# A change to a kernel

A Trainium2 kernel in raw Bass. Each change is traced through the code before it is run; then its result is given, and at the end why.

## The inputs

From the reference program:

~~~python
D_MODEL = 1024
BATCH = 1
SEQ = 512
DEPTH = 1
CHUNK = 64
EPS = 1e-6
GMLP_BLOCK = 128
GMLP_GROUPS = 4
GMLP_GROUP_DIM = 128
GMLP_WIDTH = GMLP_GROUPS * GMLP_GROUP_DIM
HG_HEADS = 8
HG_DK = 128
HG_DV = D_MODEL // HG_HEADS
HG_WIDTH = HG_HEADS * HG_DK
HG_VWIDTH = HG_HEADS * HG_DV
N_BRANCH = 2
D_FF = 4 * D_MODEL
IN_SPLITS = (GMLP_WIDTH, GMLP_WIDTH, HG_WIDTH, HG_WIDTH, HG_VWIDTH, HG_VWIDTH, D_MODEL, D_MODEL)
IN_COLS = sum(IN_SPLITS)
DEPTH_2 = 2
N_EVEN = (DEPTH_2 + 1) // 2
N_ODD = DEPTH_2 // 2
D_FF_2 = 2816
N_MOD = 9
ATT_HEADS = 4
ATT_QK_DIM = 64
ATT_V_DIM = 2 * ATT_QK_DIM
QK_COLS = ATT_HEADS * 2 * ATT_QK_DIM
ATT_WIDTH = ATT_HEADS * ATT_V_DIM
Q_BLOCK = 128
POOL_WINDOWS = (2, 4, 8, 16)
POOL_GROUPS = len(POOL_WINDOWS)
POOL_WIDTH = D_MODEL // 2
POOL_GROUP_DIM = POOL_WIDTH // POOL_GROUPS
AB_IN_WIDTH = 2 * QK_COLS + ATT_WIDTH + POOL_WIDTH
MIX_WIDTH = ATT_WIDTH + POOL_WIDTH
CONV_WIDTH = D_MODEL
CONV_K = 3
_drawn_inputs = setup_inputs
def setup_inputs(seed=0):
    out = dict(first_inputs(seed))
    for name, value in second_inputs(seed + 1).items():
        if name != "x":
            out[name + "_2"] = value
    return out
def setup_inputs(seed=0):
    import zlib
    import numpy as np
    out = dict(_drawn_inputs(seed))
    spreads = {}
    factors = {'gmlp_ln_g': 2.988,
     'gmlp_ln_b': 7.623,
     'hg_norm_g': 2.676,
     'qk_norm_g_2': 8.0,
     'lambda_q1_2': 64.0,
     'lambda_k1_2': 200.0,
     'lambda_q2_2': 4.299,
     'lambda_k2_2': 2.82,
     'subln_g_2': 2.913}
    for name, (base, spread) in spreads.items():
        noise = np.random.default_rng([zlib.crc32(name.encode()), seed]).standard_normal(out[name].shape)
        drawn = base * np.exp(spread * noise) if base else spread * noise
        out[name] = __import__('jax').numpy.asarray(drawn.astype(out[name].dtype))
    for name, factor in factors.items():
        out[name] = (out[name] * factor).astype(out[name].dtype)
    return out
~~~

## The kernel

This version passes the check below. Parts that the changes do not touch are left out, as marked.

~~~python
from contextlib import ExitStack
import concourse.bass as bass
from concourse import mybir
F32 = mybir.dt.float32
F32R = mybir.dt.float32r
I32 = mybir.dt.int32
U8 = mybir.dt.uint8
ALU = mybir.AluOpType
ACT = mybir.ActivationFunctionType
AX = mybir.AxisListType
ds = bass.ds
P = 128
EPS = 1e-6
class Steps:
    def __init__(self, sem, names, reps=1, base=0):
        self.sem, self.names, self.base, self.per = sem, list(names), base, len(names)
        assert len(set(self.names)) == self.per
        self.end = base + reps * self.per
        self.place = {n: k for k, n in enumerate(self.names)}
        self.cursor = 0
    def one(self, name):
        assert self.names[self.cursor % self.per] == name, (name, self.names[self.cursor % self.per])
        self.cursor += 1
        return 1
    def after(self, name, i=0):
        k = self.base + self.place[name] + 1
        return k + i * self.per if isinstance(i, int) else i * self.per + k
    def before(self, i=0):
        return self.base + i * self.per if isinstance(i, int) else i * self.per + self.base
# ... lines 30 to 37 left out
):
    _, S, D = x.shape
    DK = D // P
    NT = S // P
    PAN = 2 * P
# ... lines 43 to 48 left out
    QUADS = DK // 2
    HALVES = [64, 32, 16, 8, 4, 2, 1]
    LV = len(HALVES)
    MODS = w_ada_2.shape[2] // P
# ... lines 53 to 84 left out
    with ctx:
# ... lines 86 to 94 left out
        def sem(name):
            return ctx.enter_context(nc.semaphore(name))
# ... lines 97 to 113 left out
        ident = sb("ident", [P, P], F32)
        causal = sb("causal", [P, P], F32)
        cols = sb("cols", [P, 112], F32)
        mod = sb("mod", [P, 2, MODS], F32)
        b_cols = sb("b_cols", [P, 2, MODS], F32)
# ... lines 119 to 140 left out
        x_in = ar("x_in", [P, NT, D], F32, 0)
        vec_rows = ar("vec_rows", [P, P], F32, 16)
        b_rows = ar("b_rows", [MODS, 2, P], F32, 17)
# ... lines 144 to 147 left out
        sq_mix = ar("sq_mix", [P, 2, QUADS, S], F32, 32)
# ... lines 149 to 157 left out
        def level_scores(v):
            if v == LV:
                return pm[:, 0:2, :].rearrange("p b (t n) -> p (b t) n", n=P)
            return pm[:, (v + 2) % 4, :].rearrange("p (t n) -> p t n", n=P // 2)
        def per_head(buf):
            return buf[:, :, :].rearrange("p a n -> p (a n)")[:, 0:2 * 768].rearrange("p (h n) -> p h n", h=2)
        eq = per_head(de)
        sc = per_head(ql)
        kd = nt[:, :, 0:384]
        plain_ssq, plain_rstd = ev[:, 1, 0:S], ev[:, 1, S:2 * S]
        gm_in = nt
        gu = ar("gu", [P, GW // P, S], F32, 48)
        gv = ar("gv", [P, NT, GW], F32, 56)
        gy = ar("gy", [P, GW // P, S], F32, 64)
        ws_t = ar("ws_t", [P, 4, P], F32, 72)
        bn = ar("bn", [P, NT, 6], F32, 74)
        mv = ar("mv", [P, NT, 2], F32, 75)
        ada_in = ar("ada_in", [P, 2, AQ], F32, 0)
        ada_acc = ar("ada_acc", [P, AQ], F32, 18)
        ada_tr = ar("ada_tr", [P, AQ], F32, 27)
        ada_red = ar("ada_red", [P, AQ // 32], F32, 36)
        quarter_cols = ar("quarter_cols", [P, 4, P], F32, 80)
        qk = ar("qk", [P, 8, S], F32, 0)
        vv = ar("vv", [P, NT, S], F32, 16)
        pu = ar("pu", [P, 4, S], F32, 24)
        pr = ar("pr", [P, 2, 2, S], F32, 32)
        wt = ar("wt", [P, 2, S], F32, 40)
        pool_m = ar("pool_m", [P, 4, P], F32, 44)
        lam_in = ar("lam_in", [P, 4, 64], F32, 46)
        lam_pr = ar("lam_pr", [P, 64], F32, 47)
        cv = ar("cv", [P, 2, S + 2], F32, 0)
        cy = ar("cy", [P, 2, S], F32, 6)
        po = ctx.enter_context(nc.psum_tensor("po", [P, 2, 2, S], F32))
        pm = ctx.enter_context(nc.psum_tensor("pm", [P, 4, S], F32))
        raw_landed = [sem("raw_landed0"), sem("raw_landed1")]
        hi_done = sem("weight_hi_act")
# ... lines 194 to 200 stand in the diff
        masks_ready = sem("masks_ready")
        ada_landed = [sem("ada_landed0"), sem("ada_landed1")]
        gm_landed = sem("gm_landed")
        at_landed = sem("at_landed")
        query_landed = [sem("query_landed0"), sem("query_landed1")]
        stored = [sem("stored0"), sem("stored1")]
        s_pre_pe, s_pre_dve, s_pre_act = sem("pre_pe"), sem("pre_dve"), sem("pre_act")
        s_pre_pool = sem("pre_pool")
        s_n_act, s_n_dve, s_n_pe = sem("norm_act"), sem("norm_dve"), sem("norm_pe")
        s_fin_dve = sem("final_norm_dve")
        s_tail_pe, s_tail_dve = sem("tail_half_pe"), sem("tail_half_dve")
        s_r_act, s_r_dve = sem("gates_act"), sem("gates_dve")
        s_h_act, s_h_dve, s_h_pe = sem("hg_act"), sem("hg_dve"), sem("hg_pe")
        s_g_act, s_g_dve, s_g_pe = sem("gm_act"), sem("gm_dve"), sem("gm_pe")
        s_m_act, s_m_dve = sem("mix_act"), sem("mix_dve")
        s_f_act, s_f_dve, s_ada = sem("ff_act"), sem("ff_dve"), sem("ada_dve")
        s_asum, s_mod_pe, s_mod = sem("ada_sums"), sem("modulation_pe"), sem("modulation_dve")
        s_mods = sem("mods")
        s_win = sem("windows_pool")
        s_w_act, s_w_dve = sem("ffn_act"), sem("ffn_dve")
# ... lines 221 to 230 stand in the diff
        rows = [nt[:, 0, :], nt[:, 1, :], ev[:, 0, 0:S], ev[:, 0, S:2 * S], ev[:, 1, 0:S], ev[:, 1, S:2 * S],
                hid[:, 0:S], hid[:, S:2 * S]]
        TAIL = ["ffn", "01", "02", "10", "11", "12"]
        H = [slice(0, S // 2), slice(S // 2, S)]
        tail_pe, tail_dve = Steps(s_tail_pe, TAIL), Steps(s_tail_dve, TAIL)
        norm_act, norm_dve, norm_pe = {}, {}, {}
# ... lines 237 to 243 stand in the diff
                ba = norm_act[name].end
                names = [f"t{k}{half}" for half in "ab" for k in range(DK)] + [f"lo{k}" for k in range(DK)]
                norm_dve[name] = Steps(s_n_dve, names, base=bd)
                bd = norm_dve[name].end
                norm_pe[name] = Steps(s_n_pe, ["suma", "sumb"], base=bp)
                bp = norm_pe[name].end
                continue
            if name in TAIL:
                names = [f"sq{k}" for k in range(DK - 1)] + ["sq7a", "lna", "rstda", "hi0a", "hi1a", "sq7b"]
                names += ["hi2a", "hi3a", "lnb", "hi4a", "rstdb", "hi5a", "hi6a", "hi7a"]
                names += [f"hi{k}b" for k in range(DK)]
                norm_act[name] = Steps(s_n_act, names, base=ba)
                ba = norm_act[name].end
                names = [f"add{k}" for k in range(DK - 1)] + [f"t{k}{half}" for half in "ab" for k in range(DK)]
                names += [f"lo{k}" for k in range(DK)]
                norm_dve[name] = Steps(s_n_dve, names, base=bd)
                bd = norm_dve[name].end
                norm_pe[name] = Steps(s_n_pe, ["suma", "sumb"], base=bp)
                bp = norm_pe[name].end
                continue
            names = [f"sq{k}" for k in range(DK)] + ["ln", "rstd"] + [f"hi{k}" for k in range(DK)]
            names += ["plain_ln", "plain_rstd"] if name == "00" else []
            norm_act[name] = Steps(s_n_act, names, base=ba)
            ba = norm_act[name].end
            names = [f"add{k}" for k in range(DK - 2)] + ["t0"]
            for k in range(1, DK):
                names += [f"t{k}", f"lo{k - 1}"]
            names += [f"lo{DK - 1}"]
            norm_dve[name] = Steps(s_n_dve, names, base=bd)
            bd = norm_dve[name].end
            norm_pe[name] = Steps(s_n_pe, ["sum"] + (["plain_sum"] if name == "00" else []), base=bp)
            bp = norm_pe[name].end
        fin_dve = Steps(s_fin_dve, ["sqg", "sqe", "sum6", "sum7"] + [f"p{k}" for k in range(DK)]
                        + [f"x{k}" for k in range(DK)])
        fr_act = Steps(s_r_act, ["e", "l", "eq", "lq", "rq", "k", "qc", "E0"], reps=PAIRS)
        fr_dve = Steps(s_r_dve, ["a", "lf", "t"] + [f"cum{j}" for j in range(2 * NT)]
# ... lines 280 to 352 left out
                    "rs30", "p30", "w30", "y2", "mx32", "rs31", "p31", "w31", "mx33", "rs32", "p32", "w32", "yl2",
                    "rs33", "p33", "w33"]
        names_p += ["ss3"]
        names_a += ["sqo3", "lno3", "rso3", "yh3"]
        names_d += ["y3", "yl3"]
        names = []
        for g, w in enumerate(WIN):
            for m in range(w.bit_length() - 1):
                names += [f"pa{g}{m}", f"pb{g}{m}"]
            names += [f"pd{g}", f"pm{g}", f"pf{g}"]
        win_pool = Steps(s_win, names)
        at_act, at_dve, at_pe = Steps(s_a_act, names_a), Steps(s_a_dve, names_d), Steps(s_a_pe, names_p)
        cv_act = Steps(s_c_act, ["hi"], reps=PAIRS)
        cv_dve = Steps(s_c_dve, ["z"] + [f"{n}{it}{b}" for it in range(PAIRS) for n in ("y0", "y1", "y2", "lo")
                                         for b in range(2) if not (n == "lo" and b)])
        out_pe = Steps(s_o_pe, ["t0", "t1", "t2", "h0", "t3a", "t3b"])
        out_dve = Steps(s_o_dve, ["e0", "e1", "x6", "e2", "x7a", "x7b", "e3b"])
        C_MIX, C_FFN, C_FINAL, C_NG, C_CONV, C_PS, C_C, C_SUB, C_HG, C_QG = 0, 8, 16, 24, 72, 96, 100, 108, 109, 110
        def norm_cols(name):
            plain = {"mix": C_MIX, "ffn": C_FFN}
            if name in plain:
                return cols[:, plain[name]:plain[name] + DK], zero8[:, :]
            if name == "00":
                return pair_gain[:, :], mod[:, 0, 0:DK]
            l, j = int(name[0]), int(name[1])
            return mgain[:, 3 * l + j, :], mod[:, l, 3 * j * DK:(3 * j + 1) * DK]
        AHEAD = [8, 12, 17, 22, 27, 32, 37, 42, 51, 55, 59]
        x_unit = {"ffn": U_OUT, "00": U_FF + 8 * FFG - 4,
                  "01": U_FFN[0, 0, len(GROUPS) - 1] + GROUPS[-1], "02": U_ABO,
                  "10": U_FFN[0, 1, len(GROUPS) - 1] + GROUPS[-1],
                  "11": U_FFN[1, 0, len(GROUPS) - 1] + GROUPS[-1], "12": U_CO}
        def taken(eng, un, banks=2):
            s = un % 2
            eng.wait_ge(out_taken[s], un - s + 2 + banks)
        def wait_x(eng, name, k):
            taken(eng, x_unit[name] + k // 2, k % 2 + 1)
# ... lines 389 to 398 stand in the diff
                kc = src.shape[1]
                dst = w_raw[:, slot, 0:kc * PAN].rearrange("p (k n) -> p k n", k=kc)
                sp.dma_start(dst, src).then_inc(raw_landed[slot], 16)
            def view(w):
                return w.rearrange("(k p) n -> p k n", p=P)
            win = view(w_in[0])
            for h, landed in enumerate((first_landed, raw_landed[0])):
                c = slice(h * DK // 2, (h + 1) * DK // 2)
                sp.dma_start(w_raw[:, 0, h * UNIT // 2:(h + 1) * UNIT // 2].rearrange("p (k n) -> p k n", k=DK // 2),
                             win[:, c, ZF:ZF + PAN]).then_inc(landed, 16)
            for k, o in enumerate((ZQ, ZO, ZI)):
                load((k + 1) % 2, 2 * k if k else None, win[:, :, o:o + PAN])
            with sp.Fori(1, PAIRS) as i:
                for k, o in enumerate((ZF, ZQ, ZO, ZI)):
                    load(k % 2, at(i, 8, 2 * (U_HG + k) - 2), win[:, :, ds(i * PAN + o, PAN)])
            for k, o in enumerate((ZU, ZU + PAN, ZV, ZV + PAN)):
                load(k % 2, 2 * (U_GM + k) - 2, win[:, :, o:o + PAN])
            wua, wub = view(w_up_a[0]), view(w_up_b[0])
            with sp.Fori(1, PAIRS + 1) as i:
                for k, (w, o) in enumerate(((win, GB), (wub, 0), (win, GA), (wua, 0))):
                    load(k % 2, at(i, 8, 2 * (U_MIX + k - 4) - 2), w[:, :, ds(i * PAN + (o - PAN), PAN)])
            def square(w, u0, n=4):
                v = view(w)
                with sp.Fori(0, n // 2) as i:
                    for k in range(2):
                        load(k, at(i, 4, 2 * (u0 + k) - 2), v[:, :, ds(i * 2 * PAN + k * PAN, PAN)])
            square(w_out[0], U_OUT)
            wf1 = view(w_ff1[0])
            wf2 = w_ff2[0].rearrange("(g k p) n -> g p k n", p=P, k=DK)
            with sp.Fori(0, FFG) as g:
                for k in range(4):
                    load(k % 2, at(g, 16, 2 * (U_FF + k) - 2), wf1[:, :, ds(g * D + k * PAN, PAN)])
                for k in range(4):
                    load(k % 2, at(g, 16, 2 * (U_FF + 4 + k) - 2),
                         wf2[ds(g, 1), :, :, k * PAN:(k + 1) * PAN].rearrange("g p k n -> p (g k) n"))
            def ffn(l, j):
                vg, vu = view(ffn_wg_2[l, j]), view(ffn_wu_2[l, j])
                r0 = 0
                for g, n in enumerate(GROUPS):
                    u0 = U_FFN[l, j, g]
                    with sp.Fori(0, n // 2) as i:
                        load(0, at(i, 4, 2 * u0 - 2), vg[:, :, ds(i * PAN + r0, PAN)])
                        load(1, at(i, 4, 2 * u0), vu[:, :, ds(i * PAN + r0, PAN)])
                    square(ffn_wd_2[l, j, r0:r0 + n * P, :], u0 + n)
# ... lines 443 to 446 left out
            def load_heads(slot, un, h):
                sp.wait_ge(lo_done, 2 * un - 2)
                dst = w_raw[:, slot, :].rearrange("p (k two n) -> p k two n", k=DK, two=2)
                sp.dma_start(dst[:, :, 0, :], wqk[:, :, 0, h * P:(h + 1) * P]).then_inc(query_landed[slot], 16)
                sp.dma_start(dst[:, :, 1, :], wqk[:, :, 1, h * P:(h + 1) * P]).then_inc(raw_landed[slot], 16)
# ... lines 452 to 459 left out
            square(w_out_ab_2[0], U_ABO)
# ... lines 461 to 463 left out
            with sp.Fori(1, PAIRS // 2 + 1) as i:
# ... lines 465 to 467 left out
            square(w_out_c_2[0], U_CO)
            ffn(1, 1)
            for v in range(3):
                sp.wait_ge(s_o_dve, out_dve.after(f"e{v}"))
                sp.dma_start(out[0, :, v * PAN:(v + 1) * PAN].rearrange("(t p) d -> p t d", p=P),
                             ev[:, v % 2, :].rearrange("p (t d) -> p t d", t=NT)).then_inc(stored[v % 2], 16)
            sp.wait_ge(s_o_dve, out_dve.after("e3b"))
            sp.dma_start(out[0, S // 2:S, 3 * PAN:4 * PAN].rearrange("(t p) d -> p t d", p=P),
                         ev[:, 1, S:2 * S].rearrange("p (t d) -> p t d", t=NT // 2)).then_inc(stored[1], 16)
            sp.wait_ge(stored[0], 3 * 16)
            sp.wait_ge(stored[1], 2 * 16)
        @block.gpsimd
        def _(pool):
            pool.memset(ones[:, :], 1.0).then_inc(consts_ready, 1)
            pool.memset(half_ones[:, :], 0.0).then_inc(consts_ready, 1)
            pool.memset(ident[:, :], 0.0).then_inc(consts_ready, 1)
            pool.memset(causal[:, :], 0.0).then_inc(consts_ready, 1)
            pool.wait_ge(consts_ready, 4)
            pool.affine_select(out=ident[:, :], in_=ident[:, :], compare_op=ALU.not_equal, fill=1.0, base=0,
# ... lines 487 to 500 left out
            for h, half in enumerate("ab"):
# ... lines 502 to 516 left out
            for g, w in enumerate(WIN):
                src = pu[:, g, :]
                sh = 1
                for m in range(w.bit_length() - 1):
                    dst = hid[:, (m % 2) * S:(m % 2 + 1) * S]
# ... lines 522 to 525 left out
                    pool.tensor_tensor(dst[:, sh:S], src[:, sh:S], src[:, 0:S - sh], ALU.add)\
                        .then_inc(s_win, win_pool.one(f"pa{g}{m}"))
                    pool.tensor_copy(dst[:, 0:sh], src[:, 0:sh]).then_inc(s_win, win_pool.one(f"pb{g}{m}"))
                    src, sh = dst, sh * 2
# ... lines 530 to 538 left out
        def _(pe):
# ... lines 540 to 625 left out
            def first_products(un, name):
                pe.wait_ge(out_taken[0], un + 2)
                for half, cols_ in zip("ab", H):
# ... lines 629 to 652 left out
                low_rows(range(3))
                pe.wait_ge(out_taken[1], un + 2)
                if name == "mix":
                    for j in range(2, QUADS):
                        pe.wait_ge(s_pre_dve, pre_dve.after(f"x{j}b"))
                for k in range(DK):
                    if k in (0, DK // 2):
                        pe.wait_ge(hi_done, 2 * un + 3 + (k > 0))
                    for b in range(2):
                        c = slice(k * PAN + b * P, k * PAN + (b + 1) * P)
                        pe.matmul(po[:, 1, b, :], w_hi[:, 1, c], a_hi[:, k, :], start=(k == 0), stop=False)
                low_rows(range(3, DK))
                for b in range(2):
                    for k in range(DK):
                        c = slice(k * PAN + b * P, k * PAN + (b + 1) * P)
                        pe.matmul(po[:, 1, b, :], w_hi[:, 1, c], a_lo[:, k, :], start=False, stop=False)
                pe.wait_ge(lo_done, 2 * un + 4)
                for b in range(2):
                    for k in range(DK):
                        c = slice(k * PAN + b * P, k * PAN + (b + 1) * P)
                        mm = pe.matmul(po[:, 1, b, :], w_lo[:, 1, c], a_hi[:, k, :], start=False, stop=(k == DK - 1))
                    mm.then_inc(chunk_done, 1)
            def norm_sum(name):
                pe.wait_ge(norm_dve[name].sem, norm_dve[name].after(f"add{DK - 3}"))
                pe.matmul(pm[:, 0, :], ones[:, :], ssq[:, :], start=True, stop=False)
                for k in (DK - 2, DK - 1):
                    pe.wait_ge(s_n_act, norm_act[name].after(f"sq{k}"))
                    gains = sum_gain[:, k - (DK - 2), :] if name == "00" else ones[:, :]
                    mm = pe.matmul(pm[:, 0, :], gains, sq[:, k % 2, :], start=False, stop=(k == DK - 1))
                mm.then_inc(s_n_pe, norm_pe[name].one("sum"))
                if name == "00":
                    pe.wait_ge(s_fin_dve, fin_dve.after(f"p{DK - 1}"))
                    pe.matmul(pm[:, 1, :], ones[:, :], plain_ssq, start=True, stop=True)\
                        .then_inc(s_n_pe, norm_pe[name].one("plain_sum"))
            def normed(name):
                return lambda k: pe.wait_ge(norm_dve[name].sem, norm_dve[name].after(f"lo{k}"))
# ... lines 689 to 701 stand in the diff
                    for b in range(2):
# ... lines 703 to 725 stand in the diff
                    pe.wait_ge(lo_done, at(un, 2, 2))
                    pe.wait_ge(out_taken[slot], at(un, 1, 2 - slot))
                if tokens:
                    o = po[:, slot, :, :].rearrange("p b (t n) -> p (b t) n", n=PAN)
                    t = j // 4
                    for k in range(2 * (j % 4), 2 * (j % 4) + 2):
                        ah, al = a_hi[:, k, t * P:(t + 1) * P], a_lo[:, k, t * P:(t + 1) * P]
                        wh, wl = w_hi[:, slot, k * PAN:(k + 1) * PAN], w_lo[:, slot, k * PAN:(k + 1) * PAN]
                        pe.matmul(o[:, t, :], ah, wh, start=(k == 0), stop=False)
                        pe.matmul(o[:, t, :], ah, wl, start=False, stop=False)
                        mm = pe.matmul(o[:, t, :], al, wh, start=False, stop=(k == DK - 1))
                else:
                    b, k = divmod(j, DK)
                    wh = w_hi[:, slot, k * PAN + b * P:k * PAN + (b + 1) * P]
                    wl = w_lo[:, slot, k * PAN + b * P:k * PAN + (b + 1) * P]
                    o = po[:, slot, b, :]
                    pe.matmul(o, wh, a_hi[:, k, :], start=(k == 0), stop=False)
                    pe.matmul(o, wh, a_lo[:, k, :], start=False, stop=False)
                    mm = pe.matmul(o, wl, a_hi[:, k, :], start=False, stop=(k == DK - 1))
                if j % 8 == 7:
                    mm.then_inc(chunk_done, 1)
# ... lines 747 to 752 stand in the diff
                u0 = p * 4 + (U_HG + 4)
                def ahead(j0, j1):
                    for j in range(j0, j1):
                        m = j // 16
                        sixteenth(m % 2, u0 + m, m in tokens, j % 16)
                ahead(0, AHEAD[0])
                for n, v in enumerate([LV] + list(range(LV))):
                    if v == LV:
                        pe.wait_ge(s_h_dve, hg_dve.before(p))
                        pe.wait_ge(s_r_act, fr_act.after("qc", p))
                    else:
                        pe.wait_ge(s_h_dve, hg_dve.after(f"K{v}", p))
                        if v >= 2:
                            pe.wait_ge(s_h_dve, hg_dve.after(f"cp{LV if v < 4 else v - 4}", p))
                    out_v = level_scores(v)
                    for t in range(2 * NT):
                        if v == LV:
                            ks, qs = kk[:, t * P:(t + 1) * P], qq[:, t * P:(t + 1) * P]
                        else:
                            ks, qs = kl[:, v % 2, t * P:(t + 1) * P], ql[:, v % 2, t * P // 2:(t + 1) * P // 2]
                        mm = pe.matmul(out_v[:, t, :], ks, qs, start=True, stop=True)
                    mm.then_inc(s_h_pe, hg_pe.one(f"s{v}"))
                    ahead(AHEAD[n], AHEAD[n + 1])
                pe.wait_ge(s_h_dve, hg_dve.after("KD", p))
                for h in range(2):
                    for j in range(NT - 1):
                        n = (NT - 1 - j) * P
                        o = (0, 384, 640)[j]
                        dst = pm[:, 2 * h + (j > 0), (0, 0, 256)[j]:(0, 0, 256)[j] + n]
                        mm = pe.matmul(dst, kd[:, h, j * P:(j + 1) * P], eq[:, h, o:o + n], start=True, stop=True)
                    mm.then_inc(s_h_pe, hg_pe.one(f"x{h}"))
                ahead(AHEAD[LV + 1], AHEAD[LV + 2])
                pe.wait_ge(s_h_act, hg_act.after("sc1", p))
                pe.wait_ge(out_taken[1], p * 4 + (U_HG + 6))
                for h in range(2):
                    for i in range(NT):
                        dst = pm[:, h, i * P:(i + 1) * P]
                        mm = pe.matmul(dst, zi[:, i, h * P:(h + 1) * P], st[:, h * NT + i, :],
                                       start=True, stop=(i == 0))
                        for j in range(i):
                            o = (0, 384, 640)[j] + (i - 1 - j) * P
                            mm = pe.matmul(dst, zi[:, j, h * P:(h + 1) * P], sc[:, h, o:o + P],
# ... lines 795 to 808 left out
            for g in range(4):
                mm = pe.transpose(pm[:, 0, g * P:(g + 1) * P], gm_in[:, 0, g * P:(g + 1) * P], ident[:, :])
# ... lines 811 to 861 left out
            def chunk_turned(c, tokens):
                for t in tokens:
                    o = (t % 2) * PAN + (c % 2) * P
                    mm = pe.transpose(pm[:, 2 * (c // 2 % 2) + t // 2, o:o + P], xT[:, c, t * P:(t + 1) * P], ident[:, :])
                return mm
            def last_down(u0, kc, wait_k):
                def turned(v):
                    taken(pe, u0 + v)
                    if v == 2:
                        pe.wait_ge(s_o_dve, out_dve.after("e0"))
                    chunk_turned(2 * v, range(NT))
                    chunk_turned(2 * v + 1, range(NT)).then_inc(s_o_pe, out_pe.one(f"t{v}"))
                product(0, u0, kc, b_hi, b_lo, wait_k)
                product(1, u0 + 1, kc, b_hi, b_lo)
                turned(0)
                product(0, u0 + 2, kc, b_hi, b_lo)
                turned(1)
# ... lines 879 to 881 left out
                for b, cols_ in ((0, slice(0, S)), (1, H[0]), (1, H[1])):
# ... lines 883 to 897 left out
                    if b == 0:
                        turned(2)
                for h, half in enumerate("ab"):
# ... lines 901 to 1034 left out
            def transposes(k):
# ... lines 1036 to 1039 left out
                for j in range(i + 1):
                    mm = pe.transpose(po[:, 1, 0, j * P:(j + 1) * P], pr[:, k % 2, 0, j * P:(j + 1) * P], ident[:, :])
# ... lines 1042 to 1137 left out
        def _(act):
# ... lines 1139 to 1150 left out
            def norm_halves(name, u0):
# ... lines 1152 to 1154 left out
                def square(k, cols_, step):
                    act.activation(sq[:, k % 2, cols_], xT[:, k, cols_], ACT.Square).then_inc(s_n_act, na.one(step))
                def log(half):
                    act.wait_ge(s_n_pe, norm_pe[name].after(f"sum{half}"))
                    c = H["ab".index(half)]
                    act.activation(rstd[:, c], pm[:, "ab".index(half), c], ACT.Ln, bias=eps_col[:, :], scale=1.0 / D)\
                        .then_inc(s_n_act, na.one(f"ln{half}"))
                def root(half):
                    act.wait_ge(s_n_act, na.after(f"ln{half}"))
                    c = H["ab".index(half)]
                    act.activation(rstd[:, c], rstd[:, c], ACT.Exp, scale=-0.5).then_inc(s_n_act, na.one(f"rstd{half}"))
                def hi(k, half):
                    act.wait_ge(nd.sem, nd.after(f"t{k}{half}"))
                    c = H["ab".index(half)]
                    act.activation(a_hi[:, k, c], rows[k][:, c], ACT.Identity, bias=shift[:, k:k + 1])\
                        .then_inc(s_n_act, na.one(f"hi{k}{half}"))
                for k in range(DK - 1):
# ... lines 1172 to 1176 left out
                    square(k, slice(0, S), f"sq{k}")
                act.wait_ge(s_tail_dve, tail_dve.after(name))
                act.wait_ge(nd.sem, nd.after(f"add{DK - 3}"))
                square(DK - 1, H[0], "sq7a")
# ... lines 1181 to 1185 left out
                square(DK - 1, H[1], "sq7b")
# ... lines 1187 to 1239 left out
                (100, c_2.rearrange("a (k p) -> (a k) p", p=P)),
                (108, subln_g_2),
                (109, hg_norm_g),
            ]
            for at_row, src in vectors:
                act.dma_start(vec_rows[at_row:at_row + src.shape[0], :], src).then_inc(vec_landed, 16)
            for h in range(2):
                act.dma_start(vec_rows[110:112, 64 * h:64 * h + 64], qk_norm_g_2[0]).then_inc(vec_landed, 16)
            act.dma_start(b_rows[:, :, :], b_ada_2.rearrange("l (k p) -> k l p", p=P)).then_inc(vec_landed, 16)
            log_exp_table()
            def first_norm():
                na, nd = norm_act["mix"], norm_dve["mix"]
                def square(j, half):
                    act.wait_ge(s_pre_dve, pre_dve.after(f"x{j}{half}"))
                    h = "ab".index(half)
                    act.activation(sq_mix[:, h, j, :].rearrange("p (b n) -> p b n", b=2),
                                   xT[:, 2 * j:2 * j + 2, H[h]], ACT.Square).then_inc(s_n_act, na.one(f"sq{j}{half}"))
                def log(half):
                    act.wait_ge(s_n_pe, norm_pe["mix"].after(f"sum{half}"))
                    c = H["ab".index(half)]
                    act.activation(rstd[:, c], pm[:, "ab".index(half), c], ACT.Ln, bias=eps_col[:, :], scale=1.0 / D)\
                        .then_inc(s_n_act, na.one(f"ln{half}"))
                def root(half):
                    act.wait_ge(s_n_act, na.after(f"ln{half}"))
                    c = H["ab".index(half)]
                    act.activation(rstd[:, c], rstd[:, c], ACT.Exp, scale=-0.5).then_inc(s_n_act, na.one(f"rstd{half}"))
                def hi(k, half):
                    act.wait_ge(nd.sem, nd.after(f"t{k}{half}"))
                    c = H["ab".index(half)]
                    act.activation(a_hi[:, k, c], rows[k][:, c], ACT.Copy).then_inc(s_n_act, na.one(f"hi{k}{half}"))
                def first_weight_hi(h):
                    act.wait_ge((first_landed, raw_landed[0])[h], 16)
                    part = slice(h * UNIT // 2, (h + 1) * UNIT // 2)
                    act.activation(w_hi[:, 0, part], w_raw[:, 0, part], ACT.Copy).then_inc(hi_done, 1)
                for j in range(QUADS):
                    square(j, "a")
# ... lines 1276 to 1284 stand in the diff
                first_weight_hi(1)
                hi(2, "a")
                hi(3, "a")
                log("b")
                hi(4, "a")
                root("b")
                for k in range(5, DK):
                    hi(k, "a")
                for k in range(DK):
                    hi(k, "b")
                weight_hi(1, s=1)
            first_norm()
            act.wait_ge(s_pre_dve, pre_dve.after("vec"))
            act.activation(c_act[:, :], cols[:, C_C:C_C + DK], ACT.Exp, scale=-1.0)\
                .then_inc(s_pre_act, pre_act.one("ec"))
            def flat(buf):
                return buf.rearrange("p b n -> p (b n)")
            def evac(m, p):
                s = m % 2
                done(p * 4 + (U_HG + m))
                if m == 3:
                    act.activation(zi[:, :, :], po[:, s, :, :].rearrange("p b (t n) -> p (b t) n", n=PAN), ACT.Copy)\
                        .then_inc(out_taken[s], 2)
                else:
                    act.activation((ev[:, 0, :], flat(sq[:, :, :]), zo[:, :])[m], flat(po[:, s, :, :]), ACT.Copy)\
                        .then_inc(out_taken[s], 2)
            def gate_step(p, step):
                if step == "e":
                    act.wait_ge(s_r_dve, fr_dve.after("a", p))
                    act.activation(ev[:, 1, :], ev[:, 1, :], ACT.Exp).then_inc(s_r_act, fr_act.one("e"))
                elif step == "l":
                    act.wait_ge(s_r_act, fr_act.after("e", p))
                    act.activation(hid[:, :], ev[:, 1, :], ACT.Ln, bias=one_col[:, :])\
                        .then_inc(s_r_act, fr_act.one("l"))
                elif step == "eq":
                    done(p * 4 + (U_HG + 1))
                    act.activation(flat(sq[:, :, :]), flat(po[:, 1, :, :]), ACT.Exp, scale=-1.0)\
# ... lines 1322 to 1364 left out
            def pair(p, more):
# ... lines 1366 to 1394 left out
                for h in range(2):
                    for j in range(NT - 1):
                        for i in range(j + 1, NT):
                            o = (0, 384, 640)[j] + (i - 1 - j) * P
                            src = cum[:, h * S + i * P:h * S + (i + 1) * P]
                            dst = eq[:, h, o:o + P]
                            if i == j + 1:
                                ins = act.activation(dst, src, ACT.Exp)
                            else:
# ... lines 1404 to 1408 left out
                                ins = act.activation(dst, src, ACT.Exp, bias=between)
# ... lines 1410 to 1527 left out
            act.activation(ident_r[:, :], ident[:, :], ACT.Copy).then_inc(s_a_act, at_act.one("ir"))
# ... lines 1529 to 1665 left out
        def _(dve):
# ... lines 1667 to 1700 left out
            def norm_halves(name, u0, rest):
                na, nd = norm_act[name], norm_dve[name]
                gain, shift = norm_cols(name)
                def t(k, half):
                    c = H["ab".index(half)]
                    dve.scalar_tensor_tensor(rows[k][:, c], xT[:, k, c], gain[:, k:k + 1], rstd[:, c],
                                             ALU.mult, ALU.mult).then_inc(nd.sem, nd.one(f"t{k}{half}"))
                dve.wait_ge(s_n_act, na.after("rstda"))
# ... lines 1709 to 1753 left out
                    def gated(b, cols_=slice(0, S), s=s, v=v):
                        c = 2 * v + b
                        got = pm[:, 2, cols_] if cols_ is H[1] else po[:, s, b, cols_]
                        if gates is None:
                            return dve.tensor_tensor(xT[:, c, cols_], got, xT[:, c, cols_], ALU.add)
                        return dve.scalar_tensor_tensor(xT[:, c, cols_], got, gates[:, c:c + 1], xT[:, c, cols_],
                                                        ALU.mult, ALU.add)
                    dve.wait_ge(chunk_done, 2 * (u0 + v) + 1)
                    gated(0).then_inc(out_taken[s], 1)
                    if v == 3 and then in TAIL:
                        dve.wait_ge(s_tail_pe, tail_pe.after(then))
                        gated(1, H[0]).then_inc(s_tail_dve, tail_dve.one(then))
                        add_squares(then, (DK - 2,))
                        def rest():
                            dve.wait_ge(chunk_done, 2 * (u0 + 3) + 2)
                            gated(1, H[1]).then_inc(out_taken[s], 1)
                        norm_halves(then, u0, rest)
                        break
                    dve.wait_ge(chunk_done, 2 * (u0 + v) + 2)
                    gated(1).then_inc(out_taken[s], 1)
                    if v < 2 or (more and (v == 2 or then is None)):
                        weight_lo(u0 + v + 2, s=s)
                    if beside is not None:
                        beside(v)
            for s in (s_h_dve, s_m_dve, s_f_dve, s_w_dve):
                dve.sem_inc(s, 1)
            for s in range(2):
                dve.sem_inc(out_taken[s], 2)
            dve.memset(small[:, :], 0.0).then_inc(s_pre_dve, pre_dve.one("zero"))
            def turned(j, half):
                dve.wait_ge(s_pre_pe, pre_pe.after(f"x{j}{half}"))
                src = pm[:, j, :] if half == "a" else po[:, j // 2, j % 2, :]
                dve.tensor_copy(xT[:, 2 * j:2 * j + 2, H["ab".index(half)]], src.rearrange("p (b n) -> p b n", b=2))\
                    .then_inc(s_pre_dve, pre_dve.one(f"x{j}{half}"))
            def first_norm():
                na, nd = norm_act["mix"], norm_dve["mix"]
                def t(k, half):
# ... lines 1791 to 1800 stand in the diff
                dve.wait_ge(s_pre_dve, pre_dve.after("vec"))
# ... lines 1802 to 1814 stand in the diff
                    t(k, "b")
                for k in range(DK):
                    dve.wait_ge(s_n_act, na.after(f"hi{k}b"))
                    dve.tensor_tensor(a_lo[:, k, :], rows[k], a_hi[:, k, :].bitcast(F32), ALU.subtract)\
                        .then_inc(nd.sem, nd.one(f"lo{k}"))
                weight_lo(1, s=1)
            first_norm()
            for l in range(2):
                dve.wait_ge(s_pre_pe, pre_pe.after(f"b{l}"))
                dve.tensor_copy(b_cols[:, l, :], pm[:, 3 - l, 0:MODS]).then_inc(s_pre_dve, pre_dve.one(f"b{l}"))
            dve.wait_ge(s_pre_act, pre_act.after("ec"))
            dve.tensor_scalar(c_act[:, :], c_act[:, :], 1.0, None, ALU.add).then_inc(s_pre_dve, pre_dve.one("c1"))
            dve.wait_ge(s_pre_dve, pre_dve.after("c1"))
            dve.reciprocal(c_act[:, :], c_act[:, :]).then_inc(s_pre_dve, pre_dve.one("c2"))
            dve.wait_ge(s_pre_dve, pre_dve.after("c2"))
            dve.tensor_tensor(c_act[:, :], c_act[:, :], cols[:, C_C:C_C + DK], ALU.mult)\
                .then_inc(s_pre_dve, pre_dve.one("c3"))
            def halves(buf, h):
                return buf.rearrange("p (b n) -> p b n", n=2 * h)
            dve.wait_ge(consts_ready, 15)
            dve.tensor_tensor(xor_i[:, :], xor_i[:, :], col_i[:, :], ALU.bitwise_xor).then_inc(masks_ready, 1)
            dve.tensor_scalar(gt_f[:, :], dif_i[:, :], 0.0, None, ALU.is_gt).then_inc(masks_ready, 1)
            dve.wait_ge(masks_ready, 2)
            for v in range(LV):
                h = HALVES[v]
                dve.scalar_tensor_tensor(level_mask[:, v, 0:P // 2].rearrange("p (b n) -> p b n", n=h),
                                         halves(xor_i[:, :], h)[:, :, h:2 * h], float(2 * h),
                                         halves(gt_f[:, :], h)[:, :, h:2 * h],
                                         ALU.is_lt, ALU.mult).then_inc(masks_ready, 1)
            dve.tensor_scalar(level_mask[:, LV, :], dif_i[:, :], 0.0, None, ALU.is_equal).then_inc(masks_ready, 1)
            dve.memset(kl[:, :, :], 0.0).then_inc(masks_ready, 1)
            dve.wait_ge(masks_ready, LV + 4)
            def flat(buf):
                return buf.rearrange("p b n -> p (b n)")
            def decay(p, step):
                if step == "a":
                    dve.wait_ge(out_taken[0], p * 4 + (U_HG + 4))
# ... lines 1852 to 1874 left out
            def exponents(v, semaphore, steps):
                h = HALVES[v]
                c3, d3 = halves(cum[:, :], h), halves(de[:, v % 2, :], h)
                n = 2 * S // (2 * h)
                mid = c3[:, :, h - 1:h].to_broadcast([P, n, h])
                dve.tensor_tensor(d3[:, :, h:2 * h], c3[:, :, h:2 * h], mid, ALU.subtract)\
                    .then_inc(semaphore, steps.one(f"Dr{v}"))
                dve.tensor_tensor(d3[:, :, 0:h], mid, c3[:, :, 0:h], ALU.subtract)\
                    .then_inc(semaphore, steps.one(f"Dl{v}"))
            def pair(p, more):
# ... lines 1885 to 1934 left out
                for h in range(2):
                    if h:
                        scores_there(LV - 1)
                    c3 = cum[:, h * S:h * S + 384].rearrange("p (t n) -> p t n", n=P)
                    dve.tensor_tensor(kd[:, h, :].rearrange("p (t n) -> p t n", n=P),
                                      c3[:, :, P - 1:P].to_broadcast([P, NT - 1, P]), c3, ALU.subtract)\
# ... lines 1941 to 2011 left out
            def branches(i, first=False):
                u0 = i * 4 + U_MIX
                for v in range(2):
# ... lines 2015 to 2017 left out
                    dst = hid[:, :] if v == 0 else ev[:, 1, :]
                    if v == 0:
                        dve.wait_ge(s_m_dve, mix_dve.before(i))
                    dve.tensor_tensor(dst, ev[:, v, :], po[:, 1, :, :].rearrange("p b n -> p (b n)"), ALU.mult)\
# ... lines 2022 to 2079 left out
            for r in range(4):
                for q in range(4):
                    dve.tensor_copy(quarter_cols[32 * q:32 * q + 32, r, 32 * r:32 * r + 32],
                                    ident[32 * q:32 * q + 32, 32 * q:32 * q + 32]).then_inc(masks_ready, 1)
# ... lines 2084 to 2432 left out
~~~

## The check

Each version is built for the chip and then run in the instruction-level simulator with its race detector on. The run must end, and the outputs must be finite and agree with the reference within bounds. A version can fail by a data race, a semaphore race, a deadlock, NaN or inf, wrong values, a read of memory that it has not written, or a refusal by the build. The simulator fills memory that was never written with NaN and refuses most reads of bytes that still belong to an earlier tile.

## Change 1, to the kernel above

~~~diff
--- before.py
+++ after.py
@@ -194,7 +194,7 @@
         lo_done = sem("weight_lo_dve")
         chunk_done = sem("chunk_done")
         out_taken = [sem("out_taken0"), sem("out_taken1")]
-        x_landed = [sem("x_landed0"), sem("x_landed1")]
+        x_landed = [sem(f"x_landed{t}") for t in range(NT)]
         first_landed = sem("first_landed")
         vec_landed = sem("vec_landed")
         consts_ready = sem("consts_ready")
@@ -221,10 +221,9 @@
         s_a_act, s_a_dve, s_a_pe = sem("at_act"), sem("at_dve"), sem("at_pe")
         s_c_act, s_c_dve = sem("cv_act"), sem("cv_dve")
         s_o_pe, s_o_dve, s_o_act = sem("out_pe"), sem("out_dve"), sem("out_act")
-        pre_pe = Steps(s_pre_pe, [f"x{j}a" for j in range(QUADS)] + [f"x{j}b" for j in range(QUADS - 1)]
-                       + ["vec", f"x{QUADS - 1}b", "b0", "b1"])
-        pre_dve = Steps(s_pre_dve, ["zero"] + [f"x{j}a" for j in range(QUADS)] + [f"x{j}b" for j in range(QUADS - 1)]
-                        + ["vec", f"x{QUADS - 1}b", "b0", "b1", "c1", "c2", "c3"])
+        pre_pe = Steps(s_pre_pe, [f"x{j}{half}" for half in "ab" for j in range(QUADS)] + ["vec", "b0", "b1"])
+        pre_dve = Steps(s_pre_dve, ["zero"] + [f"x{j}{half}" for half in "ab" for j in range(QUADS)]
+                        + ["vec", "b0", "b1", "c1", "c2", "c3"])
         pre_pool = Steps(s_pre_pool, [f"add{j}{half}" for half in "ab" for j in (0, 2)])
         pre_act = Steps(s_pre_act, ["ec"])
         NORMS = ["mix", "ffn", "00", "01", "02", "10", "11", "12"]
@@ -237,7 +236,7 @@
         ba = bd = bp = 0
         for name in NORMS:
             if name == "mix":
-                names = ["sq0a", "sq1a", "sq2a", "sq3a", "sq0b", "sq1b", "lna", "rstda", "sq2b", "sq3b"]
+                names = ["sq0a", "sq1a", "sq2a", "sq3a", "sq0b", "sq1b", "sq2b", "lna", "rstda", "sq3b"]
                 names += ["hi0a", "hi1a", "hi2a", "hi3a", "lnb", "hi4a", "rstdb", "hi5a", "hi6a", "hi7a"]
                 names += [f"hi{k}b" for k in range(DK)]
                 norm_act[name] = Steps(s_n_act, names, base=ba)
@@ -389,10 +388,8 @@
         block = ctx.enter_context(nc.Block())
         @block.sync
         def _(sp):
-            for h in range(2):
-                sp.dma_start(x_in[:, 2 * h:2 * h + 2, :],
-                             x[0, 2 * h * P:2 * (h + 1) * P, :].rearrange("(t p) d -> p t d", p=P))\
-                    .then_inc(x_landed[h], 16)
+            for t in range(NT):
+                sp.dma_start(x_in[:, t, :], x[0, t * P:(t + 1) * P, :]).then_inc(x_landed[t], 16)
             def load(slot, free, src):
                 if free is not None:
                     sp.wait_ge(lo_done, free)
@@ -689,13 +686,13 @@
             def normed_hi(name):
                 return lambda k: pe.wait_ge(s_n_act, norm_act[name].after(f"hi{k}"))
             pe.wait_ge(consts_ready, 15)
-            def turn(j, h):
+            def turn(j, h, t):
                 dst = pm[:, j, :] if h == 0 else po[:, j // 2, j % 2, :]
                 for b in range(2):
-                    for t in range(2):
-                        mm = pe.transpose(dst[:, (2 * b + t) * P:(2 * b + t + 1) * P],
-                                          x_in[:, 2 * h + t, (2 * j + b) * P:(2 * j + b + 1) * P], ident[:, :])
-                mm.then_inc(s_pre_pe, pre_pe.one(f"x{j}{'ab'[h]}"))
+                    mm = pe.transpose(dst[:, (2 * b + t) * P:(2 * b + t + 1) * P],
+                                      x_in[:, 2 * h + t, (2 * j + b) * P:(2 * j + b + 1) * P], ident[:, :])
+                if t:
+                    mm.then_inc(s_pre_pe, pre_pe.one(f"x{j}{'ab'[h]}"))
             def first_sum_of(h):
                 for j in (0, 2):
                     pe.wait_ge(s_pre_pool, pre_pool.after(f"add{j}{'ab'[h]}"))
@@ -703,23 +700,14 @@
                         mm = pe.matmul(pm[:, h, H[h]], ones[:, :], sq_mix[:, h, j, H[b]],
                                        start=(j == 0 and b == 0), stop=(j == 2 and b == 1))
                 mm.then_inc(s_n_pe, norm_pe["mix"].one(f"sum{'ab'[h]}"))
-            pe.wait_ge(x_landed[0], 16)
-            for j in range(QUADS):
-                turn(j, 0)
-            pe.wait_ge(x_landed[1], 16)
-            for j in range(QUADS - 1):
-                turn(j, 1)
+            for h in range(2):
+                for t in range(2):
+                    pe.wait_ge(x_landed[2 * h + t], 16)
+                    for j in range(QUADS):
+                        turn(j, h, t)
             pe.wait_ge(vec_landed, 12 * 16)
-            pe.wait_ge(s_pre_dve, pre_dve.after("x2a"))
             pe.transpose(pm[:, 2, 0:112], vec_rows[0:112, :], ident[0:112, 0:112])\
                 .then_inc(s_pre_pe, pre_pe.one("vec"))
-            turn(QUADS - 1, 1)
-            pe.wait_ge(s_pre_dve, pre_dve.after("x3a"))
-            for l in range(2):
-                if l == 1:
-                    pe.wait_ge(s_pre_dve, pre_dve.after("vec"))
-                pe.transpose(pm[:, 3 - l, 0:MODS], b_rows[:, l, :], ident[0:MODS, 0:MODS])\
-                    .then_inc(s_pre_pe, pre_pe.one(f"b{l}"))
             first_sum_of(0)
             def sixteenth(slot, un, tokens, j):
                 if j == 0:
@@ -747,6 +735,9 @@
             for j in range(2):
                 pe.wait_ge(s_pre_dve, pre_dve.after(f"x{j}b"))
             first_products(U_HG, "mix")
+            for l in range(2):
+                pe.transpose(pm[:, 3 - l, 0:MODS], b_rows[:, l, :], ident[0:MODS, 0:MODS])\
+                    .then_inc(s_pre_pe, pre_pe.one(f"b{l}"))
             product(0, U_HG + 2, DK, a_hi, a_lo)
             product_tokens(1, U_HG + 3)
             def pair(p, tokens):
@@ -1276,9 +1267,9 @@
                 square(0, "b")
                 square(1, "b")
                 first_weight_hi(0)
+                square(2, "b")
                 log("a")
                 root("a")
-                square(2, "b")
                 square(3, "b")
                 hi(0, "a")
                 hi(1, "a")
@@ -1791,10 +1782,9 @@
                     c = H["ab".index(half)]
                     dve.scalar_tensor_tensor(rows[k][:, c], xT[:, k, c], cols[:, C_MIX + k:C_MIX + k + 1], rstd[:, c],
                                              ALU.mult, ALU.mult).then_inc(nd.sem, nd.one(f"t{k}{half}"))
-                for j in range(QUADS):
-                    turned(j, "a")
-                for j in range(QUADS - 1):
-                    turned(j, "b")
+                for half in "ab":
+                    for j in range(QUADS):
+                        turned(j, half)
                 dve.wait_ge(s_pre_pe, pre_pe.after("vec"))
                 dve.tensor_copy(cols[:, :], pm[:, 2, 0:112]).then_inc(s_pre_dve, pre_dve.one("vec"))
                 weight_lo(0, (0,), s=0)
@@ -1802,13 +1792,10 @@
                 dve.wait_ge(s_n_act, na.after("rstda"))
                 t(0, "a")
                 t(1, "a")
-                turned(QUADS - 1, "b")
                 t(2, "a")
                 t(3, "a")
                 weight_lo(0, (1,), s=0)
                 for k in range(4, DK):
-                    if k == DK - 2:
-                        dve.wait_ge(s_pre_dve, pre_dve.after(f"x{QUADS - 1}b"))
                     t(k, "a")
                 dve.wait_ge(s_n_act, na.after("rstdb"))
                 for k in range(DK):
~~~

### Trace

1. The hunks in order.
 - `x_landed` grows from 2 to NT = 4 semaphores.
 - `pre_pe` and `pre_dve` step lists: "vec" moves behind `x3b`.
 - The "mix" ACT names: `sq2b` moves ahead of `lna`.
 - SP: four loads of `x_in[:, t, :]` replace two.
 - PE `turn(j, h, t)`: two transposes per call, with the increment at t = 1.
 - PE start: loop h, t, j; three `s_pre_dve` waits go (x2a, x3a, vec). The vec transpose still writes `pm[:, 2, 0:112]`, and the b0/b1 transposes leave this place.
 - PE: b0/b1 (`pm` banks 3 and 2) now stand after `first_products(U_HG, "mix")`.
 - ACT: `square(2, "b")` moves ahead of `log("a")`.
 - DVE: `turned` runs all a, then all b, then vec. The late `turned(3, "b")` and the wait for x3b go.

2. Loads. For t = 0..3, SP writes x rows t*128..t*128+127 to `x_in[:, t, :]`, 128 partitions of 1024 fp32. Each DMA has its own semaphore and PE waits for 16. The Trainium skill's DMA page says that only the full 16 means the data has landed, and that DMAs sharing a semaphore can fill each other's count. Here none is shared. `turn(j, h, t)` reads `x_in[:, 2h+t]` behind `x_landed[2h+t]`, so h=0,t=0 reads tile 0, h=0,t=1 tile 1, and h=1,t=1 tile 3. These reads are covered.

3. Turn layout. Old and new both write columns (2b+t)*128. For j=0,h=0, t=0 fills columns 0:128 and 256:384, while t=1 fills 128:256 and 384:512. The increment sits on the b=1, t=1 transpose. Matmuls complete in program order, so all four blocks are finished at that count. Nothing accumulates in these banks, so clearing bits between the two visits costs nothing.

4. Step counts. PE emits x0a..x3a as 1..4, x0b..x3b as 5..8, vec 9, b0 10, b1 11. The list is built with half outer and j inner, then vec, b0, b1, which agrees. DVE emits zero 1, x0a..x3a 2..5, x0b..x3b 6..9, vec 10, b0 11, b1 12, c1..c3 13..15, which also agrees. ACT emits sq0a..sq3a, sq0b, sq1b, sq2b, lna, rstda, sq3b, hi0a; the names are in that order. `Steps.one` raises no assertion.

5. Does the DVE order still protect its own inputs? `t(k, "a")` reads columns 0:256 of `xT`, written by `turned(j, "a")`, and `t(k, "b")` reads the other half. The removed x3b wait stood before `t(6, "a")`. The squares of half b come before `sum b`, `lnb` and `rstdb`. DVE waits for `rstdb` before `t(k, "b")`, and ACT's `sq3b` itself waits for `x3b` and precedes `lnb` on ACT. The omitted Pool lines carry the adds; `sumb` waits for `add2b`. On its name and inputs that add covers sq2b and sq3b, though its own waits are left out. No fault is visible.

6. The vec transpose against the bank it reuses. `turn(2, 0, ·)` fills `pm[:, 2, :]`, and DVE empties it:
 `src = pm[:, j, :] if half == "a" else po[:, j // 2, j % 2, :]`, then `dve.tensor_copy(xT[:, 2 * j:2 * j + 2, ...], ...)`, signalled as x2a, value 4 of `s_pre_dve`.
 PE then overwrites columns 0:112 of that bank with `pe.transpose(pm[:, 2, 0:112], vec_rows[0:112, :], ident[0:112, 0:112])`.
 What holds PE back until value 4? The old line `pe.wait_ge(s_pre_dve, pre_dve.after("x2a"))` is deleted. PE's remaining waits before this point are `consts_ready` 15, `x_landed[0..3]` 16 and `vec_landed` 192. The x loads are issued by SP with no preceding wait. The vector loads are issued by ACT into fresh rows; some ACT lines before them are left out, but the printed list of vectors starts with no wait on DVE, and the x2a step is not something those loads need. The half-b transposes go to `po` and wait for no DVE step either.

7. Could a later wait close it? `first_sum_of(0)` waits for `add0a` and `add2a`, which follow the half-a squares and so the copies x0a..x3a. It stands after the vec transpose, so it orders nothing for it. DVE's `pre_pe.after("vec")` wait orders only the read of vec behind the write, not the earlier x2a read before it. Thus the x2a copy (read of `pm` bank 2, all partitions, all 512 columns) and the vec transpose (write of bank 2) are unordered. The Trainium skill's PSUM page calls a TensorE write alongside a VectorE read in one bank and quadrant a `PSUM_COLLISION`, whatever the address. Usual timing may place DVE ahead, since 16 half-b transposes lie between, but no semaphore says so.

8. The other removed waits. Bank 3, b0: the x3a copy must be finished. `first_products` is followed by b0, and PE has by then passed `add2a`, reached through sq3a and x3a, so it is ordered. Bank 2, b1: the vec copy into `cols` must be finished. `a_hi` rows come from `t`, and DVE runs `dve.wait_ge(s_pre_dve, pre_dve.after("vec"))` before `t`; the first products need those rows, so it is ordered. `pm[:, 0]` for sum a is guarded by `add0a`, through x0a. Bank 1 for sum b is reached after `add2a`, and so after x1a.

9. Deadlock check. DVE's wait for b0 stands after all of `first_norm`, including `weight_lo(1, s=1)`. PE's `first_products` needs nothing made after `first_norm`. DVE's vec step needs only PE's vec transpose, which waits for DMAs. ACT's `log("a")` behind `sq2b` needs x2b, which PE and DVE produce before sum a. No cycle is found. Operands keep legal forms: PE transposes to PSUM, fp32.

10. Weighing. The loads, counts and moved b0/b1 transposes hold. The vec transpose lost its only ordering after the x2a read of `pm` bank 2, which a race detector should report early in the run, before any output is compared. The forecast is a data race on that PSUM bank.

Verdict before the run: it fails with a data race (chance of passing: 6 in 100).

### Result

The version failed with a data race.

~~~text
PsumBankConflict: PSUM bank conflict (core 0): PE WRITE(pm) and the earlier DVE READ(pm) both use PSUM bank 6, partitions 0-31, and nothing orders them: the earlier instruction is DVE instruction #4 and engine PE is only synchronized with DVE instructions through #0.
Prior Instruction I-12490 : DVE TensorCopy wait:S[pre_pe]>=3 out=[dt.float32@xT_49_set+2048:[[4096, 128], [512, 2], [1, 256]]] in=[dt.float32@pm_set+1024:[[2048, 128], [1, 512]]]  update:S[pre_dve]++1
Current Instruction I-1344 :  PE Matmult wait:S[vec_landed]>=192 out=[dt.float32@pm_set+1024:[[2048, 128], [1, 112]]] in=[dt.float32@ident_62_set:[[128, 112], [1, 112]], dt.float32@vec_rows_88_set:[[128, 112], [1, 128]]] start_tensor_calc=True stop_tensor_calc=True is_transpose=True tile_size=(128, 128) tile_position=(0, 0)  update:S[pre_pe]++1
~~~

## Trying a fix

Steps 6 and 7 found it. PE WRITE(pm) is the vec transpose behind `vec_landed` 192; DVE READ(pm) is x2a, behind `pre_pe` 3, on the bank reported as 6. PE knows DVE only through #0, so it must wait for `s_pre_dve` value 4.

~~~diff
--- before.py
+++ after.py
@@ -707,4 +707,5 @@
                         turn(j, h, t)
             pe.wait_ge(vec_landed, 12 * 16)
+            pe.wait_ge(s_pre_dve, pre_dve.after("x2a"))
             pe.transpose(pm[:, 2, 0:112], vec_rows[0:112, :], ident[0:112, 0:112])\
                 .then_inc(s_pre_pe, pre_pe.one("vec"))
~~~

The wait holds the vec transpose until x2a has read `pm[:, 2, :]`. It cannot close a cycle: x2a needs only `pre_pe` 3, which PE raises in its half-a turns before this point. No count changes. The moved b0 and b1 transposes look ordered through `add2a` and the `hi` rows, but part of `first_products` and the Pool adds are left out, so a second hidden conflict there is the remaining risk. Chance of passing: 88 in 100.

The patched version passed the check.

The run confirms that the restored wait cures the race; the patched version was not run on a chip. It gives up only the removal of the x2a wait: PE can no longer run the vec transpose ahead of that copy. "it must wait for `s_pre_dve` value 4" is too narrow, since a wait that implies x2a would also do. The remark on `first_products` and the Pool adds rests partly on left-out lines. No other printed place needs mending.

## Why change 1 failed

The Trainium skill's PSUM page gives the deciding rule: two engines on one bank and quadrant must be ordered, whatever the columns. Before the change, the x2a wait directly before the vec transpose supplied that order for bank 2. DVE's own wait for `vec` cannot supply it, since it orders a later read.

On a chip the race is real: an overlap raises `PSUM_COLLISION` with wrong read data, and a late copy would take transposed vectors into `xT`. How often the timing hits is not run.

The trace in hindsight. The forecast was right. Step 6 decided it, by listing PE's waits before the vec transpose; step 7 ruled out the later waits. Recounted, value 4, 192 and the 16 half-b transposes hold. Steps 5, 7 and 8 lean on the Pool adds, and step 8 also on parts of `first_products`, whose lines are partly left out. The patched version keeps the new loads, the split `turn`, the step order and the moved b0/b1 transposes, and it passed, so those doubts are settled for the simulator only.

To carry over. When steps on one engine are reordered and waits are removed with them, list for each PSUM bank and quadrant accessed again the earlier accesses by other engines, reads and writes alike, and find for each the wait or chain of waits that orders it before the new access.
